# A change to a kernel

A Trainium2 kernel in raw Bass. Each change is traced through the code before it is run; then its result is given, and at the end why.

## The inputs

From the reference program:

~~~python
D_MODEL = 1024
BATCH = 1
SEQ = 1024
DEPTH = 1
DSWA_PATTERNS = ((128, 1), (512, 4), (2048, 16))
DSWA_GROUPS = 3
DSWA_HEADS = 4
DSWA_HEAD_DIM = 64
DSWA_BLOCK = 128
CONV_CH = 256
CONV_WIDTH = 31
GLA_HEADS = 4
GLA_DK = 64
GLA_DV = 128
GLA_GATE_RANK = 16
GLA_TAU = 16.0
GLA_CHUNK = 64
SB_HEADS = 4
SB_HEAD_DIM = 64
SB_BLOCK = 128
N_BRANCH = 4
D_FF = 4 * D_MODEL
NORM_EPS = 1e-6
A_QK = DSWA_GROUPS * DSWA_HEADS * DSWA_HEAD_DIM
A_OUT = DSWA_HEADS * DSWA_HEAD_DIM
C_QK = GLA_HEADS * GLA_DK
C_V = GLA_HEADS * GLA_DV
D_W = SB_HEADS * SB_HEAD_DIM
IN_SPLITS = (A_QK, A_QK, A_QK, 2 * CONV_CH, C_QK, C_QK, C_V, C_V, GLA_GATE_RANK, D_W, D_W, D_W, N_BRANCH * D_MODEL)
IN_WIDTH = sum(IN_SPLITS)
kernel_name = "hybrid_gated_parallel_mixer_block"
_drawn_inputs = setup_inputs
def setup_inputs(seed: int = 0) -> dict:
    key = jax.random.key(seed)
    ks = jax.random.split(key, 26)
    L, D = DEPTH, D_MODEL
    def nrm(k, shape, scale):
        return jax.random.normal(k, shape, jnp.float32) * scale
    def gain(k, shape):
        return 1.0 + nrm(k, shape, 0.05)
    return {
        "x": nrm(ks[0], (BATCH, SEQ, D), 1.0),
        "c": nrm(ks[1], (BATCH, D), 1.0),
        "w_ada": nrm(ks[2], (L, D, 6 * D), 0.5 * D ** -0.5),
        "b_ada": nrm(ks[3], (L, 6 * D), 0.02),
        "g_mix": gain(ks[4], (L, D)),
        "w_in": nrm(ks[5], (L, D, IN_WIDTH), D ** -0.5),
        "q_gain": gain(ks[6], (L, DSWA_HEAD_DIM)),
        "k_gain": gain(ks[7], (L, DSWA_HEAD_DIM)),
        "conv_w": nrm(ks[8], (L, CONV_WIDTH, CONV_CH), CONV_WIDTH ** -0.5),
        "conv_b": nrm(ks[9], (L, CONV_CH), 0.02),
        "conv_ln_g": gain(ks[10], (L, CONV_CH)),
        "conv_ln_b": nrm(ks[11], (L, CONV_CH), 0.02),
        "gla_w_gate": nrm(ks[12], (L, GLA_GATE_RANK, C_QK), GLA_GATE_RANK ** -0.5),
        "gla_b_gate": nrm(ks[13], (L, C_QK), 0.1),
        "gla_o_gain": gain(ks[14], (L, GLA_DV)),
        "w_br_a": nrm(ks[15], (L, A_OUT, D), A_OUT ** -0.5),
        "w_br_b": nrm(ks[16], (L, CONV_CH, D), CONV_CH ** -0.5),
        "w_br_c": nrm(ks[17], (L, C_V, D), C_V ** -0.5),
        "w_br_d": nrm(ks[18], (L, D_W, D), D_W ** -0.5),
        "w_out": nrm(ks[19], (L, D, D), D ** -0.5),
        "g_mlp": gain(ks[20], (L, D)),
        "w_up": nrm(ks[21], (L, D, D_FF), D ** -0.5),
        "w_down": nrm(ks[22], (L, D_FF, D), D_FF ** -0.5),
    }
def setup_inputs(seed=0):
    import zlib
    import numpy as np
    out = dict(_drawn_inputs(seed))
    spreads = {}
    factors = {'q_gain': 8.0,
     'k_gain': 8.0,
     'conv_b': 8.0,
     'conv_ln_g': 5.552,
     'conv_ln_b': 27.231,
     'gla_b_gate': 4.487,
     'gla_o_gain': 5.514}
    for name, (base, spread) in spreads.items():
        noise = np.random.default_rng([zlib.crc32(name.encode()), seed]).standard_normal(out[name].shape)
        drawn = base * np.exp(spread * noise) if base else spread * noise
        out[name] = __import__('jax').numpy.asarray(drawn.astype(out[name].dtype))
    for name, factor in factors.items():
        out[name] = (out[name] * factor).astype(out[name].dtype)
    return out
~~~

## The kernel

This version passes the check below. Parts that the changes do not touch are left out, as marked.

~~~python
from contextlib import ExitStack
import concourse.bass as bass
from concourse import mybir
F32 = mybir.dt.float32
F32R = mybir.dt.float32r
U8 = mybir.dt.uint8
I32 = mybir.dt.int32
ACT = mybir.ActivationFunctionType
ALU = mybir.AluOpType
AX = mybir.AxisListType
P = 128
D = 1024
S = 1024
KT = D // P
HALF = 512
# ... lines 16 to 18 left out
A_TILES = 6
# ... lines 20 to 23 left out
R_AQ, R_AK, R_AV, R_CONV, R_CQ, R_CK, R_CV, R_CR, R_DQ, R_DK, R_DV, R_LOW = 0, 6, 12, 18, 22, 24, 26, 30, 34, 36, 38, 40
PROJ_ROWS = 40 * P + RANK
# ... lines 26 to 28 left out
V_BADA, V_GMIX, V_GMLP, V_CB, V_LNG, V_LNB, V_BG, V_OG, V_QG, V_KG, V_C = 0, 48, 56, 64, 66, 68, 70, 72, 73, 74, 75
# ... lines 30 to 34 left out
def sems(nc, ctx, *names):
    Kernel.in_use += [nc.alloc_semaphore(n) for n in names]
    return Kernel.in_use[-len(names):]
# ... lines 38 to 41 left out
def feature_tiles(ap):
    return ap.rearrange("(t p) c -> p t c", p=P)
# ... lines 44 to 48 left out
class Dense:
    SLOTS = 4
    def __init__(self, nc, k, ctx, w_in):
# ... lines 52 to 60 left out
        self.hi_ready, self.lo_ready, self.done, self.copied = (
            nc.alloc_semaphore(f"dn_{s}") for s in ("hi_ready", "lo_ready", "done", "copied"))
# ... lines 63 to 70 left out
        self.first_gate = len(self.tiles) - len(gates)
# ... lines 72 to 78 left out
    def at(self, own, extra, j):
        s, width = self.slot(j), self.tiles[j][1]
        return own[:, s, :, 0:width] if s < 2 else extra[:, s - 2, :, 0:width]
# ... lines 82 to 87 left out
    def load(self, sp, j):
        column, width, row = self.tiles[j]
# ... lines 90 to 114 left out
    def store(self, sp, j, h):
        column, width, row = self.tiles[j]
# ... lines 117 to 155 left out
    def finish(self, sp, tiles):
        for h in range(NH):
            sp.wait_ge(self.stored[h], 16 * (tiles - self.early))
CONV_CH = 256
CONV_WIDTH = 31
def stage_front(nc, k, dense, x, c, w_ada, b_ada, g_mix, g_mlp, conv_w, conv_b, ln_g, ln_b, b_gate, o_gain, q_gain, k_gain):
# ... lines 162 to 174 left out
    with ExitStack() as ctx:
# ... lines 176 to 182 left out
        def at(name, offset, shape, dt=F32):
            return nc.alloc_sbuf_tensor_at(name, shape, dt, offset=base + offset)
# ... lines 185 to 298 left out
        def _(act):
# ... lines 300 to 351 left out
            for j in range(2 * C, N_TILES):
# ... lines 353 to 359 left out
                if j == VAR_AFTER:
                    act.wait_ge(var_done, 1)
                    nc.scalar.activation(rinv[:, :], ps_stat.rearrange("p h c -> p (h c)"), ACT.Ln, scale=1.0 / CONV_CH,
                                         bias=k.eps[:, 0:1]).then_inc(logged, 1)
# ... lines 364 to 435 left out
        def _(dve):
# ... lines 437 to 442 left out
            def chain(n, first=0, last=KT):
# ... lines 444 to 452 left out
                for kt in range(first, last):
# ... lines 454 to 456 left out
                    if kt == 0:
                        ins = nc.vector.tensor_scalar(total, part, ck, None, ALU.mult)
                    else:
                        dve.wait_ge(ada_step, n * KT + kt)
                        ins = nc.vector.scalar_tensor_tensor(out=total, in0=part, scalar=ck, in1=total, op0=ALU.mult, op1=ALU.add)
# ... lines 462 to 480 left out
            def tap(j):
                for c in range(C):
                    if j == 0:
                        ins = nc.vector.tensor_scalar(acc[:, c, :], padded[:, c, 0:S], k.taps[:, c, 0:1],
                                                      k.cols[:, V_CB + c:V_CB + c + 1], ALU.mult, ALU.add)
                    else:
                        dve.wait_ge(tapped, C * (j - 1) + c + 1)
                        ins = nc.vector.scalar_tensor_tensor(out=acc[:, c, :], in0=padded[:, c, j:j + S], scalar=k.taps[:, c, j:j + 1],
# ... lines 489 to 540 left out
            for c in range(C):
                nc.vector.scalar_tensor_tensor(out=centred[:, c, :], in0=ps_stat.rearrange("p h c -> p (h c)"), scalar=-1.0 / CONV_CH,
                                               in1=acc[:, c, :], op0=ALU.mult, op1=ALU.add).then_inc(centred_ready, 1)
# ... lines 544 to 548 left out
            for c in range(C):
                dve.wait_ge(normed, c + 1)
                nc.vector.tensor_scalar(centred[:, c, :], acc[:, c, :], k.cols[:, V_LNG + c:V_LNG + c + 1],
                                        k.cols[:, V_LNB + c:V_LNB + c + 1], ALU.mult, ALU.add).then_inc(scaled, 1)
# ... lines 553 to 555 left out
def split_product(nc, out, w_hi, w_lo, x_hi, x_lo, first=True, last=True, reopened=False):
# ... lines 557 to 563 left out
BF = 2
NB = D_FF // (BF * P)
TT = S // P
def stage_close(nc, k, dense, w_br, x, w_out, w_up, w_down, out):
# ... lines 568 to 575 left out
    with ExitStack() as ctx:
        def at(name, kb, shape, dt=F32):
            return nc.alloc_sbuf_tensor_at(name, shape, dt, offset=k.h_base + kb * 1024)
# ... lines 579 to 608 left out
        square = at("tl_square", 32, [P, BF, NH, HALF])
# ... lines 610 to 614 left out
        y_in = sems(nc, ctx, *(f"mg_y_in{t}" for t in range(Y_TILES)))
        b_in = sems(nc, ctx, "mg_b_in0", "mg_b_in1")
        g_in = sems(nc, ctx, *(f"mg_in{t}" for t in range(LOGIT_RING)))
        (y_hi_ready, y_lo_ready, b_hi_ready, b_lo_ready, y_done, gate_ready, gated, used) = sems(
            nc, ctx, "mg_y_hi_ready", "mg_y_lo_ready", "mg_b_hi_ready", "mg_b_lo_ready", "mg_y_done", "mg_gate_ready", "mg_gated", "mg_used")
        raw_in = sems(nc, ctx, "tl_raw_in0", "tl_raw_in1")
        rest_in = sems(nc, ctx, *(f"tl_raw_row_in{t}" for t in range(REST, KT)))
        x_in = sems(nc, ctx, *(f"tl_x_in{t}" for t in range(TT)))
        unit_in = sems(nc, ctx, *(f"tl_unit_in{i}" for i in range(len(unit))))
        (diag_ready, gain_done, gain_ready, scaled, hi_ready, lo_ready, mj_hi_ready, mj_lo_ready, out_done, evicted, squared, logged, rooted, normed,
         turned, weighted, shifted, h_hi_ready, h_lo_ready, t_step, t_hi_ready, t_lo_ready, unit_scaled, unit_summed, slot_hi_ready, slot_lo_ready,
         up_done, taken, combined, relu_ready, square_ready, u_hi_ready, u_lo_ready, down_done, summed, out_stored) = sems(
# ... lines 627 to 647 left out
        def row(rows, t):
# ... lines 649 to 705 left out
        def _(sp):
# ... lines 707 to 722 left out
            def load_logits(m):
# ... lines 724 to 729 left out
                for h in range(NH):
                    sp.wait_ge(dense.stored[h], 16 * (dense.first_gate + m - dense.early + 1))
# ... lines 732 to 736 left out
            def load_unit(kind, b, key):
                u = unit_of(kind, b, key)
                if kind == "down":
                    row, column = (b * BF + key[1]) * P, key[0] * HALF
# ... lines 741 to 825 left out
        def _(act):
# ... lines 827 to 837 left out
            def split(t):
# ... lines 839 to 842 left out
                nc.scalar.activation(row(row_hi, t), raw_at(t), ACT.Copy).then_inc(hi_ready, 1)
# ... lines 844 to 866 left out
            def norm(tt):
# ... lines 868 to 872 left out
                nc.scalar.activation(rinv[:, tt:tt + 1], ss[:, tt:tt + 1], ACT.Ln, scale=1.0 / D, bias=k.eps[:, 0:1]).then_inc(logged, 1)
# ... lines 874 to 880 left out
            def relu(b, f, h):
# ... lines 882 to 890 left out
                nc.scalar.activation(square[:, f, h, :], bank(2 * f + h), ACT.Relu).then_inc(relu_ready, 1)
# ... lines 892 to 896 left out
            def high_hidden(b, q):
# ... lines 898 to 901 left out
                nc.scalar.activation(hidden_at(u_hi, b)[:, f, h * HALF:(h + 1) * HALF], square[:, f, h, :], ACT.Copy).then_inc(u_hi_ready, 1)
# ... lines 903 to 996 left out
        def _(pe):
# ... lines 998 to 1017 left out
            def out_tile(tt, c, t0, t1):
                slot = tt % 2
                for t in range(t0, t1):
                    cols = slice(c * HALF, (c + 1) * HALF)
                    last = split_product(nc, pair(slot)[:, c, :], mj_hi[:, slot, t:t + 1, :], mj_lo[:, slot, t:t + 1, :],
                                         row(row_hi, t)[:, cols].unsqueeze(1), row(row_lo, t)[:, cols].unsqueeze(1),
                                         first=(t == 0), last=(t == KT - 1))
# ... lines 1025 to 1033 left out
            def plain(f, kh, h, b):
# ... lines 1035 to 1041 left out
                return split_product(nc, bank(2 * f + h), slot_hi[slot(j)], slot_lo[slot(j)], tokens_of(h_hi, h, kh), tokens_of(h_lo, h, kh),
                                     first=(kh == 0), last=(kh == 1))
# ... lines 1044 to 1133 left out
        def _(dve):
            def merge(m):
# ... lines 1136 to 1142 left out
                else:
# ... lines 1144 to 1146 left out
                    nc.vector.tensor_tensor(merged[:, n], merged[:, n], g, ALU.add).then_inc(used, 1)
# ... lines 1148 to 1150 left out
            def low_row(t):
                dve.wait_ge(hi_ready, t + 1)
                nc.vector.tensor_tensor(row(row_lo, t), raw_at(t), row(row_hi, t).bitcast(F32), ALU.subtract).then_inc(lo_ready, 1)
# ... lines 1154 to 1160 left out
            def sum_units(b, n):
# ... lines 1162 to 1164 left out
                if n == 1:
# ... lines 1166 to 1169 left out
                    nc.vector.tensor_tensor(s1[:, :, :], a21[:, :, :], a22[:, :, :], ALU.add).then_inc(unit_summed, 1)
# ... lines 1171 to 1195 left out
            def evict(tt):
                dve.wait_ge(x_in[tt], 16)
                for c in range(NH):
                    cols = slice(c * HALF, (c + 1) * HALF)
                    dve.wait_ge(out_done, NH * tt + c + 1)
                    nc.vector.tensor_tensor(x1[:, tt, cols], x1[:, tt, cols], pair(tt % 2)[:, c, :], ALU.add).then_inc(evicted, 1)
# ... lines 1202 to 1204 left out
            def modulate(tt):
# ... lines 1206 to 1209 left out
                nc.vector.tensor_tensor(full, full, k.mod[:, M_SH2:M_SH2 + KT].unsqueeze(2).to_broadcast([P, KT, P]), ALU.add).then_inc(shifted, 1)
# ... lines 1211 to 1213 left out
            def difference(n):
# ... lines 1215 to 1228 left out
                elif n == 3:
                    nc.vector.tensor_tensor(t1, t1, t2, ALU.add).then_inc(t_step, 1)
                elif n == 4:
                    nc.vector.tensor_tensor(t2, high(22), t1, ALU.subtract).then_inc(t_step, 1)
                elif n == 5:
                    nc.vector.tensor_tensor(t2, t2, low(22), ALU.add).then_inc(t_step, 1)
# ... lines 1235 to 1240 left out
                else:
                    nc.vector.tensor_tensor(t4, t4, low(21), ALU.add).then_inc(t_step, 1)
# ... lines 1243 to 1245 left out
            def combine(b, n):
                u2 = first_product[:, :]
                if n == 1:
                    dve.wait_ge(up_done, up_count(b, P6))
                    dve.wait_ge(taken, b - PLAIN + 1)
                    nc.vector.tensor_tensor(u2, u2, bank(1), ALU.add).then_inc(combined, 1)
                elif n == 2:
# ... lines 1253 to 1255 left out
                    nc.vector.tensor_tensor(square[:, 1, 1, :], u2, bank(3), ALU.add).then_inc(combined, 1)
                elif n == 3:
                    dve.wait_ge(combined, combined_count(b, 2))
                    nc.vector.tensor_tensor(square[:, 1, 1, :], square[:, 1, 1, :], bank(2), ALU.add).then_inc(combined, 1)
                elif n == 4:
                    dve.wait_ge(up_done, up_count(b, P3))
                    nc.vector.tensor_tensor(square[:, 0, 1, :], u2, bank(2), ALU.add).then_inc(combined, 1)
                else:
                    dve.wait_ge(up_done, up_count(b, P4))
                    nc.vector.tensor_tensor(square[:, 1, 0, :], u2, bank(3), ALU.add).then_inc(combined, 1)
# ... lines 1266 to 1269 left out
            def square_relu(b, f, h):
                n = QUADS.index((f, h)) if b == 0 else 2 * f + h
                dve.wait_ge(relu_ready, 4 * b + n + 1 if b < PLAIN else 4 * PLAIN + b - PLAIN + 1)
                nc.vector.tensor_tensor(square[:, f, h, :], square[:, f, h, :], square[:, f, h, :], ALU.mult).then_inc(square_ready, 1)
# ... lines 1274 to 1303 left out
            def accumulate(b, c, tt):
# ... lines 1305 to 1311 left out
                nc.vector.tensor_tensor(x1[:, tt, cols], x1[:, tt, cols], bank(4 + n % 4), ALU.add).then_inc(summed, 1)
# ... lines 1313 to 1425 left out
UNIT_STEP = (1, 4, 8)
A_HEADS = 4
E = 64
MASKED = -1e30
ROW = A_HEADS * E + 2 * A_HEADS
def query_tokens(ap, g, u):
    if g == 0:
        return ap[..., u * P:(u + 1) * P]
    if g == 1:
        r, b = u // 2, u % 2
        return ap[..., bass.ds(r + 4 * P * b, P, step=4)]
    return ap[..., bass.ds(u, P, step=8)]
def key_tokens(ap, g, u):
    if key_tiles(g, u) == 1:
        return query_tokens(ap, g, u)
# ... lines 1441 to 1443 left out
def head_slot(h):
    return 2 * (h % 2) + h // 2
def key_tiles(g, u):
    return 2 if (g == 0 and u > 0) or (g == 1 and u % 2 == 1) else 1
def stage_window(nc, k, dense):
    UNITS = [(g, u) for g in (2, 1, 0) for u in range(8)]
# ... lines 1450 to 1456 stand in the diff
    ROWS = 6
    TT = S // P
    HE = A_HEADS * E
    slopes = [2.0 ** (-8.0 * (i + 1) / 12) for i in range(12)]
    TILES = [(g, which, j) for g in (2, 1, 0) for which in range(2) for j in range(2)]
    PAIRS_IN = [(g, which) for g in (2, 1, 0) for which in range(2)]
    RANKED = {22: (0, 6), 23: (6, 8)}
    WEIGHED = {23: (0, 6), 24: (6, 8)}
    SUMMED = {23: (0, 2), 24: (2, 4), 25: (4, 6), 26: (6, 8)}
    with ExitStack() as ctx:
        base = -(-nc.sbuf_base // 64) * 64
        def at(name, kb, shape, dt=F32):
            return nc.alloc_sbuf_tensor_at(name, shape, dt, offset=base + int(kb * 1024))
# ... lines 1470 to 1479 stand in the diff
        other = at("wa_other", 110, [P, 2 * P])
        prob = at("wa_prob", 84, [P, 3, A_HEADS, 2 * P])
        probT = at("wa_probT", 96, [P, 2, A_HEADS * 2, P])
        rows = at("wa_row", 104, [P, ROWS, ROW])
# ... lines 1484 to 1490 left out
        yT = qk[:, 4:6, :]
        own = qk[:, 6:8, :].rearrange("p t s -> p (t s)").rearrange("p (t c) -> p t c", c=HE)
        first_ps = ctx.enter_context(nc.psum_tensor("wa_ps_first", [P, NH, HALF], F32))
        second_ps = ctx.enter_context(nc.psum_tensor("wa_ps_second", [P, NH, HALF], F32))
        third_ps = ctx.enter_context(nc.psum_tensor("wa_ps_third", [P, 2, HALF], F32))
        ps_n = (first_ps, second_ps)
        ps_s = first_ps[:, :, :].rearrange("p a (b k) -> p (a b) k", k=2 * P)
# ... lines 1498 to 1505 stand in the diff
        scored, biased, max_ready, negmax_ready, exped, p_turned, p_copied, o_done, o_copied = sems(
            nc, ctx, "wa_scored", "wa_biased", "wa_max_ready", "wa_negmax_ready", "wa_exped", "wa_p_turned", "wa_p_copied",
            "wa_o_done", "wa_o_copied")
        stored = sems(nc, ctx, *(f"wa_stored{i}" for i in range(ROWS)))
        part_in, ranked, weighed, step, merged, y_turned, y_copied = sems(
            nc, ctx, "wa_part_in", "wa_ranked", "wa_weighed", "wa_step", "wa_merged", "wa_y_turned", "wa_y_copied")
        block = ctx.enter_context(nc.Block())
# ... lines 1513 to 1519 stand in the diff
            return own_stat[:, UNITS[n][1]] if n >= LAST else rows[:, n % ROWS, HE:ROW]
        def span(n):
            return slice(2 * P - P * key_tiles(*UNITS[n]), 2 * P)
        @block.sync
        def _(sp):
            def load_v(i):
# ... lines 1526 to 1532 stand in the diff
                first = tile_of(g, which, 0)
                sp.dma_start(qk[:, first:first + 2, :], feature_tiles(k.proj[row:row + 2 * P, :])).then_inc(qk_in[m], 16)
            def load_part(i):
                for s in range(ROWS):
                    sp.wait_ge(stored[s], 16 * len([n for n in range(8 * (i + 1)) if n % ROWS == s]))
# ... lines 1538 to 1547 stand in the diff
            dense.move(sp, FROM + PREPARE)
            for n, (g, u) in enumerate(UNITS):
                dense.move(sp, FROM + PREPARE + pieces_before(n) // 3)
                if n == 9:
# ... lines 1552 to 1554 left out
                if n < LAST:
                    sp.wait_ge(o_copied, n + 1)
                    sp.wait_ge(exped, A_HEADS * (n + 1))
                    tokens = k.window[2 - g].rearrange("(m r) c -> r m c", r=UNIT_STEP[g])
                    stream, first = ((0, u * P), (u // 2, (u % 2) * P), (u, 0))[g]
                    sp.dma_start(tokens[stream, first:first + P, :], rows[:, n % ROWS, :]).then_inc(stored[n % ROWS], 16)
            dense.move(sp, FROM + PREPARE + DURING + 1)
            y_rows = feature_tiles(k.mix[Y_A * P:Y_B * P, :])
            for half in range(NH):
                if half == 1:
                    dense.move(sp, FROM + PREPARE + DURING + MERGING - 1)
                sp.wait_ge(y_copied, half + 1)
                sp.dma_start(y_rows[:, :, half * HALF:(half + 1) * HALF], yT[:, :, half * HALF:(half + 1) * HALF]).then_inc(k.window_stored, 16)
            dense.move(sp, FROM + PREPARE + DURING + MERGING - 1)
        @block.scalar
        def _(act):
            def rank_weights(u0, u1):
                act.wait_ge(ranked, 2 if u0 else 1)
                nc.scalar.activation(weight[:, :, u0:u1, :], below[:, :, u0:u1, :], ACT.Exp, scale=E ** -0.5).then_inc(weighed, 1)
            def high_square(t):
# ... lines 1575 to 1577 left out
                nc.scalar.activation(sq_hi[:, t % 2], sq[:, t % 2], ACT.Copy).then_inc(sq_hi_ready, 1)
# ... lines 1579 to 1583 left out
            for t in range(len(TILES)):
# ... lines 1585 to 1587 left out
                nc.scalar.activation(sums, sums, ACT.Ln, scale=1.0 / E, bias=k.eps[:, 0:1]).then_inc(logged, 1)
# ... lines 1589 to 1593 left out
            for n in range(N + 2):
                if n in WEIGHED:
                    rank_weights(*WEIGHED[n])
                if n >= 2:
                    m = n - 2
                    act.wait_ge(p_turned, m + 1)
                    if m >= 2:
                        act.wait_ge(o_done, m - 1)
                    cols = A_HEADS * key_tiles(*UNITS[m])
                    nc.scalar.activation(probT[:, m % 2, 0:cols, :], ps_t[:, 0:cols, :], ACT.Copy).then_inc(p_copied, 1)
                if n < N:
                    act.wait_ge(negmax_ready, n + 1)
                    for h in range(A_HEADS):
                        nc.scalar.activation(prob[:, n % 3, head_slot(h), span(n)], prob[:, n % 3, head_slot(h), span(n)], ACT.Exp,
                                             bias=negmax[:, n % 2, h:h + 1], scale=E ** -0.5,
                                             accum_out=stats(n)[:, A_HEADS + h:A_HEADS + h + 1]).then_inc(exped, 1)
                dense.serve(act, FROM + PREPARE + pieces_before(n) // 3)
            dense.serve(act, FROM + PREPARE + DURING + MERGING - 1)
        @block.tensor
        def _(pe):
            def sums(t):
# ... lines 1615 to 1619 left out
                for h in range(NH):
                    cols = slice(h * HALF, (h + 1) * HALF)
                    nc.tensor.matmul(ps_n[t % 2][:, h, :], head_ones[:, :], sq_hi[:, t % 2, cols], start=True, stop=False)
                    last = nc.tensor.matmul(ps_n[t % 2][:, h, :], head_ones[:, :], sq_lo[:, t % 2, cols], start=False, stop=True)
                last.then_inc(summed, 1)
            def turn_values(n):
                if n % 4 == 0:
                    pe.wait_ge(v_in[n // 4], 16)
                if n >= 2:
                    pe.wait_ge(v_copied, n - 1)
                for a in range(2):
# ... lines 1631 to 1637 stand in the diff
                if n == 0:
                    pe.wait_ge(normed, len(TILES))
                else:
                    pe.wait_ge(biased, n)
                for h in range(A_HEADS):
                    part_rows = slice(E * (h % 2), E * (h % 2) + E)
                    last = nc.tensor.matmul(ps_s[:, head_slot(h), span(n)], query_tokens(qk[part_rows, tile_of(g, 0, h // 2), :], g, u),
                                            key_tokens(qk[part_rows, tile_of(g, 1, h // 2), :], g, u), start=True, stop=True)
                last.then_inc(scored, 1)
            def turn(n):
# ... lines 1648 to 1651 left out
                for h in range(A_HEADS):
                    for j in range(kt):
                        last = nc.tensor.transpose(ps_t[:, h * kt + j, :], prob[:, n % 3, head_slot(h), (2 - kt + j) * P:(3 - kt + j) * P], k.ident[:, :])
                last.then_inc(p_turned, 1)
            def values(n):
# ... lines 1657 to 1662 left out
                for h in range(A_HEADS):
                    for j in range(kt):
                        last = nc.tensor.matmul(ps_o[:, n % 2, h * E:(h + 1) * E], probT[:, n % 2, h * kt + j, :],
                                                v_tok[:, n - kt + 1 + j, h * E:(h + 1) * E], start=(j == 0), stop=(j == kt - 1))
                last.then_inc(o_done, 1)
# ... lines 1668 to 1679 left out
            for t in range(len(TILES)):
                if t in (0, 1, 3):
                    first = 4 * (t - t // 3)
# ... lines 1683 to 1701 left out
        def _(dve):
            count = [0]
            def link(ins):
                count[0] += 1
                ins.then_inc(step, 1)
# ... lines 1707 to 1716 left out
            def merge(u0, u1):
# ... lines 1718 to 1730 left out
                for i in range(3):
                    o = outs[i].rearrange("p t (h e) -> p t h e", e=E)
                    last = nc.vector.tensor_tensor(o, o, weight[:, i, u0:u1].unsqueeze(3).to_broadcast([P, u1 - u0, A_HEADS, E]), ALU.mult)
                link(last)
                link(nc.vector.tensor_tensor(outs[2], outs[2], outs[0], ALU.add))
                nc.vector.tensor_tensor(outs[2], outs[2], outs[1], ALU.add).then_inc(merged, 1)
            def square(t):
                g, which, j = TILES[t]
                dve.wait_ge(qk_in[t // 2], 16)
                if t >= 2:
                    dve.wait_ge(summed, t - 1)
                tile = qk[:, tile_of(g, which, j), :]
                nc.vector.tensor_tensor(sq[:, t % 2], tile, tile, ALU.mult).then_inc(squared, 1)
            def low_square(t):
                dve.wait_ge(sq_hi_ready, t + 1)
                nc.vector.tensor_tensor(sq_lo[:, t % 2], sq[:, t % 2], sq_hi[:, t % 2].bitcast(F32), ALU.subtract).then_inc(sq_lo_ready, 1)
            def copy_values(first):
                for n in range(first, first + 4):
                    dve.wait_ge(turned, n + 1)
                    nc.vector.tensor_copy(v_tok[:, 2 * n:2 * n + 2, :].rearrange("p u e -> p (u e)"), ps_v[:, n % 2, :]).then_inc(v_copied, 1)
            def norm(t):
                g, which, j = TILES[t]
                dve.wait_ge(rooted, t + 1)
                row = V_KG if which else V_QG
# ... lines 1755 to 1786 stand in the diff
            for n in range(N + 3):
                if n < N:
                    g, u = UNITS[n]
                    dve.wait_ge(scored, n + 1)
# ... lines 1791 to 1794 left out
                    nc.vector.tensor_tensor(prob[:, n % 3, :, span(n)], ps_s[:, :, span(n)],
                                            bias[:, 4 * g:4 * g + 4, span(n)], ALU.add).then_inc(biased, 1)
# ... lines 1797 to 1803 left out
                    nc.vector.tensor_scalar(negmax[:, n % 2, :], stats(n)[:, 0:A_HEADS],
                                            -(E ** -0.5), None, ALU.mult).then_inc(negmax_ready, 1)
                if n >= 3:
                    m = n - 3
                    dve.wait_ge(o_done, m + 1)
                    place = own[:, UNITS[m][1], :] if m >= LAST else rows[:, m % ROWS, 0:HE]
                    nc.vector.tensor_copy(place, ps_o[:, m % 2, 0:HE]).then_inc(o_copied, 1)
# ... lines 1811 to 1820 left out
        def _(pool):
            pool.wait_ge(k.linear_stored, 16 * 4)
            nc.gpsimd.iota(rel[:, :], pattern=[[-1, 2 * P]], base=P, channel_multiplier=1,
# ... lines 1824 to 1826 left out
            pool.wait_ge(bias_scaled, 12)
            nc.gpsimd.affine_select(out=bias[:, :, :], in_=bias[:, :, :], compare_op=ALU.is_ge, fill=MASKED, base=P,
                                    pattern=[[0, 12], [-1, 2 * P]], channel_multiplier=1).then_inc(bias_cut, 1)
            pool.wait_ge(bias_cut, 1)
            nc.gpsimd.affine_select(out=bias[:, :, :], in_=bias[:, :, :], compare_op=ALU.is_ge, fill=MASKED, base=0,
                                    pattern=[[0, 12], [1, 2 * P]], channel_multiplier=-1).then_inc(bias_cut, 2)
            dense.lower(pool, FROM + PREPARE + DURING + MERGING)
GLA_HEADS = 4
GLA_TAU = 16.0
CH = P
N_CH = S // CH
LEVELS = 7
def stage_gla(nc, k, w_gate, dense):
    FROM = dense.piece // 3
    PREPARE, LEVEL, STATE, NORM = 8, 7, 2, 5
    HEAD = 6
    PAIRS = N_CH // 2
    GROUPS = (LEVELS + 1) * PAIRS
    with ExitStack() as ctx:
        last_decay = ctx.enter_context(nc.sbuf_tensor("gl_last", [P, 2, N_CH], F32))
        base = -(-nc.sbuf_base // 64) * 64
        def at(name, kb, shape, dt=F32):
            return nc.alloc_sbuf_tensor_at(name, shape, dt, offset=base + kb * 1024)
        q = at("gl_q", 0, [P, 2, S])
        kk = at("gl_k", 8, [P, 2, S])
        cum = at("gl_cum", 16, [P, 2, S])
# ... lines 1853 to 1855 left out
        k_tok = at("gl_k_tok", 32, [P, N_CH, 2 * P])
        v_tok = at("gl_v_tok", 40, [P, N_CH, GLA_HEADS * P])
        vT = at("gl_vT", 56, [P, GLA_HEADS, S])
# ... lines 1859 to 1864 left out
        carry = at("gl_carry", 96, [P, 2, N_CH, CH])
        parts = at("gl_parts", 88, [P, 2, 2 * S])
        rT = at("gl_rT", 88, [P, GLA_HEADS, S])
        above = at("gl_above", 88, [P, LEVELS + 2, P])
        pair_xor = at("gl_xor", 93, [P, P], I32)
        s_index = at("gl_s_index", 94, [P, P], I32)
# ... lines 1871 to 1876 stand in the diff
        bank = ctx.enter_context(nc.psum_tensor("gl_bank", [P, 6, HALF], F32))
        low_in, qk_in, v_in, r_in, pre_done, act_step, dve_step, carry_ready, turned, copied = sems(
            nc, ctx, *(f"gl_{s}" for s in ("low_in", "qk_in", "v_in", "r_in", "pre_done", "act_step", "dve_step", "carry_ready", "turned", "copied")))
        index_ready, xor_ready, parted, masks, mask_ready, att_zeroed, dist_ready, decayed, parts_ready, scored, taken = sems(
            nc, ctx, *(f"gl_{s}" for s in ("index_ready", "xor_ready", "parted", "masks", "mask_ready", "att_zeroed", "dist_ready", "decayed",
                                           "parts_ready", "scored", "taken")))
        update_done, state_ready, o_done, o_copied, squared, summed, gate_step, used = sems(
            nc, ctx, *(f"gl_{s}" for s in ("update_done", "state_ready", "o_done", "o_copied", "squared", "summed", "gate_step", "used")))
# ... lines 1885 to 1900 left out
        def _(sp):
            sp.wait_ge(k.stick_stored, 16)
            dense.finish(sp, dense.first_gate - R_CONV)
            sp.dma_start(low[:, :], k.proj[R_LOW * P:R_LOW * P + RANK, :]).then_inc(low_in, 16)
            sp.dma_start(wg[:, :], w_gate[0]).then_inc(low_in, 16)
            sp.dma_start(vT[:, :, :], feature_tiles(k.proj[R_CV * P:(R_CV + 4) * P, :])).then_inc(v_in, 16)
            sp.dma_start(q[:, :, :], feature_tiles(k.proj[R_CQ * P:(R_CQ + 2) * P, :])).then_inc(qk_in, 16)
            sp.dma_start(kk[:, :, :], feature_tiles(k.proj[R_CK * P:(R_CK + 2) * P, :])).then_inc(qk_in, 16)
# ... lines 1909 to 1915 stand in the diff
                sp.dma_start(k.mix[(Y_C + h) * P:(Y_C + h + 1) * P, :], oT[:, h, :]).then_inc(k.linear_stored, 16)
            dense.move(sp, FROM + PREPARE + LEVEL + STATE + NORM - 1)
        @block.gpsimd
        def _(pool):
# ... lines 1920 to 1938 left out
            dense.lower(pool, FROM + PREPARE)
            for j in range(2, LEVELS + 1):
                distances(j)
                dense.lower(pool, FROM + PREPARE + j - 1)
            dense.lower(pool, FROM + PREPARE + LEVEL + STATE + NORM)
        @block.tensor
        def _(pe):
# ... lines 1946 to 1951 left out
            def turn_keys(n):
                pe.wait_ge(copied, N_CH + n - 1)
# ... lines 1954 to 1956 left out
            def level(j, m):
                n = j * PAIRS + m
                if n == 2:
                    pe.wait_ge(copied, N_CH + N_CH // 2)
# ... lines 1961 to 1984 left out
            def outputs(n):
# ... lines 1986 to 1999 left out
                last.then_inc(o_done, 1)
# ... lines 2001 to 2014 left out
            pe.wait_ge(v_in, 16)
# ... lines 2016 to 2040 left out
        def _(act):
            count = [0]
            def link(ins):
                count[0] += 1
                ins.then_inc(act_step, 1)
# ... lines 2046 to 2049 left out
            def square(h):
                nc.scalar.activation(sq[:, h % 2], oT[:, h, :], ACT.Square).then_inc(squared, 1)
            dense.serve(act, FROM + 1)
            act.wait_ge(pre_done, 1)
            for c in range(2):
                last = nc.scalar.activation(pre[:, c, :], pre_bank(c).rearrange("p h c -> p (h c)"), ACT.Identity,
                                            bias=k.cols[:, V_BG + c:V_BG + c + 1])
# ... lines 2057 to 2072 left out
            for n in range(N_CH):
                act.wait_ge(o_done, n + 1)
# ... lines 2075 to 2077 left out
            act.wait_ge(o_copied, N_CH)
# ... lines 2079 to 2082 left out
            def gate_link(ins):
                steps[0] += 1
                ins.then_inc(gate_step, 1)
# ... lines 2086 to 2101 left out
        def _(dve):
            def step(ins, n):
                ins.then_inc(dve_step, 1)
                dve.wait_ge(dve_step, n)
            def level_parts(j):
                dve.wait_ge(decayed, j)
                if j == 2:
                    dve.wait_ge(turned, N_CH + N_CH // 2)
# ... lines 2110 to 2151 left out
            dve.wait_ge(qk_in, 32)
# ... lines 2153 to 2157 left out
            for n in range(N_CH // 2):
                dve.wait_ge(turned, N_CH + n + 1)
# ... lines 2160 to 2167 left out
            for n in range(N_CH - 1):
                dve.wait_ge(update_done, n + 1)
                if n >= 1:
                    dve.wait_ge(o_done, n)
                for c in range(2):
                    new = state[:, (n + 1) % 2, c, :]
                    part = turn_bank(n)[:, c * P:(c + 1) * P]
                    if n == 0:
                        ins = nc.vector.tensor_copy(new, part)
                    else:
                        dve.wait_ge(state_ready, 2 * n)
                        ins = nc.vector.scalar_tensor_tensor(out=new, in0=state[:, n % 2, c, :], scalar=last_decay[:, c, n:n + 1],
                                                             in1=part, op0=ALU.mult, op1=ALU.add)
                    ins.then_inc(state_ready, 1)
# ... lines 2182 to 2189 left out
def stage_stick(nc, k, dense):
    FROM = dense.piece // 3
    HEAD, EACH = 6, 2
    LAG = 4
    with ExitStack() as ctx:
# ... lines 2195 to 2197 left out
        qk = ctx.enter_context(nc.sbuf_tensor("sb_qk", [P, 4, S], F32))
# ... lines 2199 to 2201 left out
        vT = ctx.enter_context(nc.sbuf_tensor("sb_vT", [P, 2, S], F32))
# ... lines 2203 to 2212 left out
        v_loaded, q_loaded, turned, v_copied, below_set, below_cut, matrices_ready = sems(
            nc, ctx, "sb_v_loaded", "sb_q_loaded", "sb_turned", "sb_v_copied", "sb_below_set", "sb_below_cut", "sb_matrices_ready")
        (z_done, mag_ready, exped, logged, plus_ready, cut, hi_ready, lo_ready, passed, cum_done, arg_ready, w_ready, w_cut, o_done, o_copied,
         z_read) = sems(
# ... lines 2217 to 2240 left out
        def _(sp):
            sp.wait_ge(k.conv_stored, 16)
            dense.finish(sp, dense.early + 6)
            sp.dma_start(vT[:, :, :], feature_tiles(k.proj[R_DV * P:(R_DV + 2) * P, :])).then_inc(v_loaded, 16)
            sp.dma_start(qk[:, :, :], feature_tiles(k.proj[R_DQ * P:(R_DQ + 4) * P, :])).then_inc(q_loaded, 16)
# ... lines 2246 to 2248 left out
            sp.dma_start(feature_tiles(k.mix[Y_D * P:Y_TILES * P, :]), yT[:, :, :]).then_inc(k.stick_stored, 16)
        @block.tensor
        def _(pe):
# ... lines 2252 to 2286 left out
            def values(n):
# ... lines 2288 to 2297 left out
                last.then_inc(o_done, 1)
# ... lines 2299 to 2318 left out
        def _(dve):
            def take_scores(n):
# ... lines 2321 to 2325 left out
                nc.vector.tensor_scalar(zs[:, n % 4, :, c], ps_z[:, :, c], E ** -0.5, None, ALU.mult).then_inc(z_read, 1)
            def softplus(n):
# ... lines 2328 to 2333 left out
                nc.vector.scalar_tensor_tensor(out=plus[:, n % 2, :, c], in0=zs[:, n % 4, :, c], scalar=0.0, in1=mag[:, n % 2, :, c],
                                               op0=ALU.max, op1=ALU.add).then_inc(plus_ready, 1)
# ... lines 2336 to 2339 left out
            def argument(n):
                c = cols(n)
                dve.wait_ge(cum_done, n + 1)
                if n >= 3:
                    dve.wait_ge(o_done, n - 2)
                nc.vector.tensor_tensor(w[:, n % 3, :, c], zs[:, n % 4, :, c], ps_c[:, :, c], ALU.subtract).then_inc(arg_ready, 1)
            def take(s):
                dve.wait_ge(o_done, [n for n in range(N) if segment(n) == s][-1] + 1)
# ... lines 2348 to 2367 left out
        def _(act):
            def logs(n):
# ... lines 2370 to 2377 left out
                nc.scalar.activation(mag[:, n % 2, :, c], mag[:, n % 2, :, c], ACT.Ln, bias=1.0).then_inc(logged, 1)
# ... lines 2379 to 2428 left out
def build(nc, a, out):
    k = Kernel()
    Kernel.in_use = []
    k.proj = nc.dram_tensor("proj", (PROJ_ROWS, S), F32, kind="Internal").ap()
# ... lines 2433 to 2435 left out
    with ExitStack() as ctx:
        def sb(name, shape, dt=F32):
            return ctx.enter_context(nc.sbuf_tensor(name, shape, dt))
        k.ident = sb("ident", [P, P])
# ... lines 2440 to 2448 left out
        k.ss = sb("tl_ss", [P, S // P])
        k.rinv = sb("tl_rinv", [P, S // P])
        with ExitStack() as front:
            k.h_hi = front.enter_context(nc.sbuf_tensor("h_hi", [P, KT, S], F32R))
# ... lines 2453 to 2458 stand in the diff
                        a["conv_ln_g"], a["conv_ln_b"], a["gla_b_gate"], a["gla_o_gain"], a["q_gain"], a["k_gain"])
            recycle_semaphores(nc)
            stage_stick(nc, k, dense)
            stage_gla(nc, k, a["gla_w_gate"], dense)
# ... lines 2463 to 2481 left out
~~~

## The check

Each version is built for the chip and then run in the instruction-level simulator with its race detector on. The run must end, and the outputs must be finite and agree with the reference within bounds. A version can fail by a data race, a semaphore race, a deadlock, NaN or inf, wrong values, a read of memory that it has not written, or a refusal by the build. The simulator fills memory that was never written with NaN and refuses most reads of bytes that still belong to an earlier tile.

## Change 1, to the kernel above

~~~diff
--- before.py
+++ after.py
@@ -1450,7 +1450,7 @@
     N = len(UNITS)
     LAST = 2 * 8
     FROM = dense.piece // 3
-    HEAD, PREPARE, DURING, MERGING = 6, 8, 6, 4
+    HEAD, PREPARE, DURING, MERGING = 3, 8, 6, 4
     UNIT_PIECES = 3 * DURING
     def pieces_before(n):
         return min(UNIT_PIECES, 3 * (n // 4) + min(n % 4, 3))
@@ -1470,10 +1470,10 @@
         qk = at("wa_qk", 0, [P, 12, S])
         v_tok = at("wa_v_tok", 48, [P, N, HE])
         bias = at("wa_bias", 72, [P, 12, 2 * P])
-        vT = at("wa_vT", 84, [P, 2, 2, S])
+        vT = [at("wa_vT0", 112, [P, 2, S]), at("wa_vT1", 84, [P, 2, S])]
         sq = at("wa_sq", 100, [P, 2, S])
         sq_lo = at("wa_sq_lo", 100, [P, 2, S], F32R)
-        sq_hi = at("wa_sq_hi", 112, [P, 2, S], F32R)
+        sq_hi = at("wa_sq_hi", 92, [P, 2, S], F32R)
         head_ones = at("wa_head_ones", 120, [P, P], F32R)
         rel = at("wa_rel", 108, [P, 2 * P])
         odd = at("wa_odd", 109, [P, 2 * P], I32)
@@ -1498,8 +1498,7 @@
         ps_t = second_ps[:, :, :].rearrange("p a (b k) -> p (a b) k", k=P)
         ps_v = ps_o = third_ps
         odd_step, = sems(nc, ctx, "wa_odd_step")
-        qk_in = sems(nc, ctx, *(f"wa_qk_in{m}" for m in range(A_TILES)))
-        v_in = sems(nc, ctx, *(f"wa_v_in{g}" for g in range(3)))
+        qk_in, v_in = k.qk_in, k.v_in
         squared, sq_hi_ready, sq_lo_ready, ones_ready, summed, logged, rooted, normed, turned, v_copied, rel_ready, bias_scaled, bias_cut = sems(
             nc, ctx, "wa_squared", "wa_sq_hi_ready", "wa_sq_lo_ready", "wa_ones_ready", "wa_summed", "wa_logged", "wa_rooted", "wa_normed",
             "wa_turned", "wa_v_copied", "wa_rel_ready", "wa_bias_scaled", "wa_bias_cut")
@@ -1513,7 +1512,7 @@
         def tile_of(g, which, j):
             return 4 * g + 2 * which + j
         def pieces_at(t):
-            return 1 + (t % 2 if t >= 3 else 0) + (t == len(TILES) - 1)
+            return 2 if 1 <= t <= 9 else 1
         def halves_by(t):
             return (HEAD + sum(pieces_at(i) for i in range(t))) // 3
         def stats(n):
@@ -1526,7 +1525,7 @@
                 row = (R_AV + 2 * (2 - i)) * P
                 if i >= 2:
                     sp.wait_ge(turned, 4 * (i - 1))
-                sp.dma_start(vT[:, i % 2], feature_tiles(k.proj[row:row + 2 * P, :])).then_inc(v_in[i], 16)
+                sp.dma_start(vT[i % 2][:, :, :], feature_tiles(k.proj[row:row + 2 * P, :])).then_inc(v_in[i], 16)
             def load_qk(m):
                 g, which = PAIRS_IN[m]
                 row = ((R_AK if which else R_AQ) + 2 * g) * P
@@ -1538,10 +1537,8 @@
                 sp.dma_start(part[:, i], k.window[i].rearrange("(t p) c -> p t c", p=P)).then_inc(part_in, 16)
             sp.wait_ge(k.linear_stored, 16 * 4)
             dense.finish(sp, dense.first_gate)
-            load_v(0)
-            load_qk(0)
             load_v(1)
-            for m in range(1, A_TILES):
+            for m in range(4, A_TILES):
                 load_qk(m)
             dense.move(sp, FROM)
             load_v(2)
@@ -1631,7 +1628,7 @@
                     g, u = UNITS[2 * n + a]
                     for c in range(2):
                         last = nc.tensor.transpose(ps_v[:, n % 2, (2 * a + c) * P:(2 * a + c + 1) * P],
-                                                   query_tokens(vT[:, n // 4 % 2, c, :], g, u), k.ident[:, :])
+                                                   query_tokens(vT[n // 4 % 2][:, c, :], g, u), k.ident[:, :])
                 last.then_inc(turned, 1)
             def scores(n):
                 g, u = UNITS[n]
@@ -1755,32 +1752,35 @@
                 tile = qk[:, tile_of(g, which, j), :]
                 nc.vector.scalar_tensor_tensor(out=tile, in0=tile, scalar=k.cols[:, row:row + 1], in1=ps_n[t % 2][:, :, :].rearrange("p h c -> p (h c)"),
                                                op0=ALU.mult, op1=ALU.mult).then_inc(normed, 1)
+            def biases(first):
+                for i in range(first, first + 4):
+                    place = 4 * (i // 4) + head_slot(i % 4)
+                    slope = -slopes[i] * UNIT_STEP[i // 4] * E ** 0.5
+                    if i < 8:
+                        ins = nc.vector.tensor_scalar(bias[:, place, :], rel[:, :], slope, None, ALU.mult)
+                    else:
+                        ins = nc.vector.scalar_tensor_tensor(out=bias[:, place, :], in0=rel[:, :], scalar=slope, in1=other[:, :],
+                                                             op0=ALU.mult, op1=ALU.add)
+                    ins.then_inc(bias_scaled, 1)
+            square(0)
+            square(1)
+            low_square(0)
+            copy_values(0)
+            low_square(1)
+            copy_values(4)
             dve.wait_ge(rel_ready, 2)
             nc.vector.tensor_scalar(odd[:, :], odd[:, :], 1, None, ALU.bitwise_and).then_inc(odd_step, 1)
             dve.wait_ge(odd_step, 1)
             nc.vector.tensor_scalar(other[:, :], odd[:, :], MASKED, None, ALU.mult).then_inc(odd_step, 1)
             dve.wait_ge(odd_step, 2)
-            for i in range(12):
-                place = 4 * (i // 4) + head_slot(i % 4)
-                slope = -slopes[i] * UNIT_STEP[i // 4] * E ** 0.5
-                if i < 8:
-                    ins = nc.vector.tensor_scalar(bias[:, place, :], rel[:, :], slope, None, ALU.mult)
-                else:
-                    ins = nc.vector.scalar_tensor_tensor(out=bias[:, place, :], in0=rel[:, :], scalar=slope, in1=other[:, :],
-                                                         op0=ALU.mult, op1=ALU.add)
-                ins.then_inc(bias_scaled, 1)
-            square(0)
-            square(1)
-            copy_values(0)
-            low_square(0)
-            copy_values(4)
-            low_square(1)
             for t in range(len(TILES)):
                 if t + 2 < len(TILES):
                     square(t + 2)
                 norm(t)
                 if t == 1:
                     copy_values(8)
+                if 2 <= t < 5:
+                    biases(4 * (t - 2))
                 if t + 2 < len(TILES):
                     low_square(t + 2)
             dve.wait_ge(bias_cut, 3)
@@ -1871,6 +1871,8 @@
         distance = at("gl_parting", 95, [P, P])
         mask = at("gl_mask", 104, [P, LEVELS + 1, P], I32)
         state = at("gl_state", 108, [P, 2, 2, P])
+        next_qk = at("gl_next_qk", 16, [P, 8, S])
+        next_vT = at("gl_next_vT", 112, [P, 2, S])
         sq = att[:, 0:2].rearrange("p m r x -> p m (r x)")
         rinv = att[:, 2:4].rearrange("p m r x -> p m (r x)")
         sig = q
@@ -1909,7 +1911,13 @@
             dense.move(sp, FROM + PREPARE + LEVEL)
             sp.wait_ge(scored, GROUPS)
             sp.dma_start(rT[:, :, :], feature_tiles(k.proj[R_CR * P:(R_CR + 4) * P, :])).then_inc(r_in, 16)
+            dense.finish(sp, dense.first_gate)
+            sp.dma_start(next_vT[:, :, :], feature_tiles(k.proj[(R_AV + 4) * P:(R_AV + 6) * P, :])).then_inc(k.v_in[0], 16)
             dense.move(sp, FROM + PREPARE + LEVEL + STATE)
+            sp.wait_ge(o_done, N_CH)
+            for m, row in enumerate((R_AQ + 4, R_AK + 4, R_AQ + 2, R_AK + 2)):
+                first = (4, 6, 0, 2)[m]
+                sp.dma_start(next_qk[:, first:first + 2, :], feature_tiles(k.proj[row * P:(row + 2) * P, :])).then_inc(k.qk_in[m], 16)
             for h in range(GLA_HEADS):
                 dense.move(sp, FROM + PREPARE + LEVEL + STATE + h)
                 sp.wait_ge(used, 3 * h + 3)
@@ -2453,6 +2461,8 @@
             k.h_lo = front.enter_context(nc.sbuf_tensor("h_lo", [P, KT, S], F32R))
             k.conv_stored, k.stick_stored, k.linear_stored, k.window_stored = (
                 nc.alloc_semaphore(n) for n in ("conv_stored", "stick_stored", "linear_stored", "window_stored"))
+            k.qk_in = [nc.alloc_semaphore(f"wa_qk_in{m}") for m in range(A_TILES)]
+            k.v_in = [nc.alloc_semaphore(f"wa_v_in{g}") for g in range(3)]
             k.h_base = nc.sbuf_base - 2 * KT * S * 4
             dense = Dense(nc, k, front, a["w_in"])
             stage_front(nc, k, dense, a["x"], a["c"], a["w_ada"], a["b_ada"], a["g_mix"], a["g_mlp"], a["conv_w"], a["conv_b"],
~~~

### Trace

1. Hunks in order.
   - H1: window `HEAD` goes from 6 to 3.
   - H2: `vT` becomes two tiles (KiB 112-120 and 84-92), and `sq_hi` moves from 112 to 92 (92-100).
   - H3: `qk_in` and `v_in` become `k.qk_in` and `k.v_in`.
   - H4: `pieces_at` becomes 2 for t = 1..9, else 1.
   - H5: `load_v` indexes the list.
   - H6: the window drops `load_v(0)` and `load_qk(0..3)`.
   - H7: the transpose operand becomes `vT[n // 4 % 2][:, c, :]`.
   - H8: DVE order changes. The squares come first, and the biases move to t = 2, 3, 4.
   - H9: gla gains `next_qk` (16-48) and `next_vT` (112-120).
   - H10: gla's sync queue fills them and increments `k.v_in[0]` and `k.qk_in[0..3]`.
   - H11: `build` allocates those nine semaphores.

2. H1 and H4, piece totals. Before: 6 + 12 + 5 (t = 3, 5, 7, 9, 11) + 1 = 24. After: 3 + 1 + 9*2 + 2 = 24. Both give `halves_by(12)` = 8 = `PREPARE`. The totals agree.

3. H2, space inside the window. `prob` is 3*4*256*4 = 12 KiB at 84-96, over `vT1` (84-92) and the first half of `sq_hi` (92-100). The first `prob` write is on DVE after `dve.wait_ge(bias_cut, 3)`. By then `norm(11)` has waited `rooted`, which follows ACT's Ln over the sums of tile 11, so PE's last reads of `sq_hi` are over. `copy_values(4)` waited `turned` to 8, so `vT1` is dead. `probT` (96-104) is written by ACT later still. `rows` ends at 104 KiB + 6336 B, below 112. `vT0` ends at 120, where `head_ones` begins. These overlaps are ordered.

4. H5 and H7. `load_v(2)` targets `vT[0]` and waits `turned` >= 4, so turns 0..3 have read it. For n = 0..3 the index n // 4 % 2 is 0, for n = 4..7 it is 1, for n = 8..11 it is 0. Shape `[P, S]` goes into `query_tokens` as before. This is consistent.

5. H8, waits. The order is now square 0, square 1, low 0, copy 0..3, low 1, copy 4..7. `low_square(0)` needs `sq_hi_ready` 1, which rests on `squared`, issued earlier. Turn n waits `v_copied` >= n - 1, and copy n waits `turned` >= n + 1, so two slots alternate without a cycle. PE may place the turns before or after `sums(t)`; neither needs a later DVE step for t = 0 or 1. `biases` runs with first = 0, 4, 8, giving 12 increments of `bias_scaled`. Pool waits for 12 and then raises `bias_cut` to 1 and 3, and DVE waits for 3 after the loop. `other` is complete through `odd_step` 2 before any bias. Closed.

6. H8 with H6: may the window start too early? `square(0)` formerly followed `rel_ready`, which rests on `k.linear_stored`; now it waits only `qk_in[0]`. It writes `sq` at 100-108, above gla's `rT` (88-104) in part. DVE's own gla work is earlier in its queue; the gate tail and the behaviour at a Block's end are not printed. `copy_values(0)` writes `v_tok` 48-56, over the tail of gla's `v_tok`, dead after `o_done`. `copy_values(4)` reaches 56-64 but needs `turned` 5, hence `v_in[1]`, whose load follows `linear_stored`. `norm(0)` is behind that too. What remains rests on unseen lines, and no fault follows from the printed ones.

7. H3 and H11. `recycle_semaphores` after the front concerns `Kernel.in_use`, as far as its name and `sems` show. The nine new ones come from `nc.alloc_semaphore` and do not enter that list. Each has one DMA of 16 and a wait for 16. Indices: m = 0..3 in gla and 4, 5 in the window; v 0 in gla, 1 and 2 in the window. No count is doubled, and one semaphore per in-flight slot is what the Trainium skill's DMA page asks.

8. H10, rows and slots. `PAIRS_IN` starts (2,0), (2,1), (1,0), (1,1), with rows AQ+4, AK+4, AQ+2, AK+2, which match. `tile_of` gives 8, 10, 4, 6; minus 4 is 4, 6, 0, 2, which matches `(4, 6, 0, 2)[m]`. V of group 2 is `R_AV + 4`, which matches `load_v(0)`. Rows and tile numbers are right.

9. H10, progress of `dense.finish(sp, dense.first_gate)`. It sits after the move to FROM + 15 rather than after all of gla. Whether all first_gate tiles are stored at that point depends on lines that are not printed. Not decided.

10. H9, lifetimes. `next_qk` 16-48 overlays `cum`, lines 1853 to 1855, `k_tok` and part of `v_tok`. Its loads wait `o_done` >= `N_CH`, after the last output matmul. `next_vT` begins above `state`, which ends at 110. The place of `oT` is left out.

11. H9, who writes the bytes the window reads? The window never fills `qk` tiles 4..11 or `vT0`'s first load. It relies on `next_qk` at gla offset 16 KiB being `wa_qk` tile 4 at window offset 4 * 4 KiB = 16 KiB. Are the two `base` values equal?
    - Window: the first statement inside its `ExitStack` is `base = -(-nc.sbuf_base // 64) * 64`.
    - Gla: `last_decay = ctx.enter_context(nc.sbuf_tensor("gl_last", [P, 2, N_CH], F32))` comes before the same formula. `N_CH` = 1024 / 128 = 8, so it takes 2*8*4 = 64 bytes per partition.
    - `last_decay` is released with gla's stack. With entry base B, the window uses ceil64(B) and gla uses ceil64(B + 64) = ceil64(B) + 64, whatever B modulo 64 is.

    No printed line between the stages allocates 64 bytes; the lines from 2463 are left out.

12. The consequence in elements. 64 bytes are 16 float32. Gla writes token s of tile 4 at window byte 16 KiB + 64 + 4s, so the window reads token s - 16 at position s. Window positions 0..15 of tile 4 fall in the last 64 bytes of gla's `kk` (gla 8-16 KiB), which are finite and written. Positions 0..15 of tile 5 are the last 16 tokens of tile 4, and so on. Tile 11's last 16 tokens land in the window's `v_tok` and are never read as keys. The same holds for `vT0`: its first 16 columns hold bytes below `next_vT`, and the rest are 16 tokens late.

13. Is the shift harmless because q, k and v all move? No. V for group 2 moves, but V for group 1 (`load_v(1)`) and all of group 0 are loaded at the right place, and outputs go to token-indexed rows. Group 1 pairs shifted q and k with unshifted v, group 2's result lands 16 tokens off, and wrapped columns come from another feature tile. The errors are large and, in the q/k path, finite. Whether the 64 bytes before `next_vT` were ever written by an earlier stage is not printed; unwritten bytes would be NaN.

14. Weighing. Space, counts, indices and the new DVE order close. Step 11 is independent of schedule: the prefetch is written 64 bytes above where the window reads. The reads hit mostly freshly written finite data, so the first failure expected is a mismatch with the reference. A refused or NaN read at `vT0`'s first 64 bytes is the next possibility, then an early-start race or a stall in `finish`. It passes only if unseen lines make the bases equal.

Verdict before the run: it gives wrong values (chance of passing: 17 in 100).

### Result

The version read memory that it had not written, or went out of bounds.

~~~text
RuntimeError: Attempt to read data for sbuf tensor wa_qk_7444 (id: 83) accessed memory that's potentially conflicting with
  - gl_next_qk_5762 (line 1849, 
~~~

## Trying a fix

The message says that a read through `wa_qk_7444` (id 83) met bytes recorded for `gl_next_qk_5762`, allocated in gla; it is cut inside its parenthesis after line 1849. The change fills the bytes as `next_qk`, then `square` reads them through the separate tensor `wa_qk`, which dropped its loads 0..3. An overlapping address hands nothing over: the bytes still belong to the tensor that wrote them. `vT` has the same slip with `wa_vT0`. Step 11's arithmetic is a second error: `last_decay` takes 2*8*4 = 64 bytes, so gla's base is 64 higher. A repair can use one tensor per handover, used by both stages, placed at the window's base. Reloading in the window would undo the prefetch; padding either base alone would leave two owners. Taking the base before `last_decay` serves both.

~~~diff
--- before.py
+++ after.py
@@ -1465,11 +1465,11 @@
     SUMMED = {23: (0, 2), 24: (2, 4), 25: (4, 6), 26: (6, 8)}
     with ExitStack() as ctx:
-        base = -(-nc.sbuf_base // 64) * 64
+        base = k.window_base
         def at(name, kb, shape, dt=F32):
             return nc.alloc_sbuf_tensor_at(name, shape, dt, offset=base + int(kb * 1024))
-        qk = at("wa_qk", 0, [P, 12, S])
+        qk = k.window_qk
         v_tok = at("wa_v_tok", 48, [P, N, HE])
         bias = at("wa_bias", 72, [P, 12, 2 * P])
-        vT = [at("wa_vT0", 112, [P, 2, S]), at("wa_vT1", 84, [P, 2, S])]
+        vT = [k.window_vT, at("wa_vT1", 84, [P, 2, S])]
         sq = at("wa_sq", 100, [P, 2, S])
         sq_lo = at("wa_sq_lo", 100, [P, 2, S], F32R)
@@ -1844,4 +1844,5 @@
     GROUPS = (LEVELS + 1) * PAIRS
     with ExitStack() as ctx:
+        k.window_base = -(-nc.sbuf_base // 64) * 64
         last_decay = ctx.enter_context(nc.sbuf_tensor("gl_last", [P, 2, N_CH], F32))
         base = -(-nc.sbuf_base // 64) * 64
@@ -1872,6 +1873,6 @@
         mask = at("gl_mask", 104, [P, LEVELS + 1, P], I32)
         state = at("gl_state", 108, [P, 2, 2, P])
-        next_qk = at("gl_next_qk", 16, [P, 8, S])
-        next_vT = at("gl_next_vT", 112, [P, 2, S])
+        k.window_qk = nc.alloc_sbuf_tensor_at("wa_qk", [P, 12, S], F32, offset=k.window_base)
+        k.window_vT = nc.alloc_sbuf_tensor_at("wa_vT0", [P, 2, S], F32, offset=k.window_base + 112 * 1024)
         sq = att[:, 0:2].rearrange("p m r x -> p m (r x)")
         rinv = att[:, 2:4].rearrange("p m r x -> p m (r x)")
@@ -1913,10 +1914,10 @@
             sp.dma_start(rT[:, :, :], feature_tiles(k.proj[R_CR * P:(R_CR + 4) * P, :])).then_inc(r_in, 16)
             dense.finish(sp, dense.first_gate)
-            sp.dma_start(next_vT[:, :, :], feature_tiles(k.proj[(R_AV + 4) * P:(R_AV + 6) * P, :])).then_inc(k.v_in[0], 16)
+            sp.dma_start(k.window_vT[:, :, :], feature_tiles(k.proj[(R_AV + 4) * P:(R_AV + 6) * P, :])).then_inc(k.v_in[0], 16)
             dense.move(sp, FROM + PREPARE + LEVEL + STATE)
             sp.wait_ge(o_done, N_CH)
             for m, row in enumerate((R_AQ + 4, R_AK + 4, R_AQ + 2, R_AK + 2)):
-                first = (4, 6, 0, 2)[m]
-                sp.dma_start(next_qk[:, first:first + 2, :], feature_tiles(k.proj[row * P:(row + 2) * P, :])).then_inc(k.qk_in[m], 16)
+                first = (8, 10, 4, 6)[m]
+                sp.dma_start(k.window_qk[:, first:first + 2, :], feature_tiles(k.proj[row * P:(row + 2) * P, :])).then_inc(k.qk_in[m], 16)
             for h in range(GLA_HEADS):
                 dense.move(sp, FROM + PREPARE + LEVEL + STATE + h)
~~~

The loads and reads now use the same tensors at one base, and tile indices 8, 10, 4, 6 match `tile_of`. Seen from gla, the destinations move down 64 bytes: the q/k loads cover the tail of `kk`, likely dead once `o_done` reaches `N_CH`, and V still starts above `state`. Window space is unchanged. The left-out lines leave an early write over gla's output, the order of those overlays and a stall in `dense.finish` open, but a pass is more likely. Chance of passing: 77 in 100.

The patched version passed the check.

The run confirms that the patched version passes the whole check; it was not run on a chip. It cures the fault and keeps the whole prefetch, with no wait added. The handles and the common base were not tested apart, so neither is proven alone, and `base = k.window_base` now ties the window to gla. That `square` makes the refused read is inferred, since the message names no instruction. The printed lines show no further place to mend.

## Why change 1 failed

The rule that decides the case is the check's own: most reads, under another tensor, of bytes that "still belong to an earlier tile" are refused. Before the change the window filled every tile of `qk` and `vT` through its own tensors, by `load_qk` and `load_v`, so writer and reader agreed on name and address whatever base gla had.

The address needs a rule of its own: two stages that hand over memory by offset must count from one base, or count the difference in. The naming alone matters only to the checker. By the code's arithmetic the 64-byte shift would also give a chip prefetched q, k and v (q and k of groups 2 and 1, v of group 2) that are 16 tokens late, hence wrong results (not run).

The trace in hindsight. Step 11 asked the right question, "who writes the bytes the window reads?", and found the 64-byte offset correctly. It then went on as if the read would be carried out. Steps 12 and 13 worked out values for a read that the check's own text refuses. Step 8 closed on "Rows and tile numbers are right" without comparing the name written with the name read. By the check's rule that difference would draw the refusal with equal bases too.

Step 14 placed a refused read second and limited it to the first 64 bytes of `vT0`, when every prefetched q and k tile is affected. Step 12 is also loose on `vT0`: only feature tile 0's first 16 columns lie below `next_vT`, while feature tile 1's hold feature tile 0's last 16 tokens. The wrong-values fault that it named as first is real by the arithmetic, but the refusal comes earlier. The patched version has neither fault.

To carry over. When one stage prefetches into memory that a later stage reads, check that both use the same tensor handle, which fixes the address as well, before matching tile numbers. Where addresses are counted from a base in each stage, check that the two bases come to the same address, or count the difference in. This holds also for the tensors placed around a shared one, which must not overlap bytes of it that are live.
